# A change to a kernel

A Trainium2 kernel in Tile. Each change is traced through the code before it is run; then its result is given, and at the end why.

## The inputs

From the reference program:

~~~python
D_MODEL = 1024
BATCH = 1
SEQ = 512
DEPTH = 2
GRID_W = 64
CTX_LEN = 256
N_EVEN = (DEPTH + 1) // 2
N_ODD = DEPTH // 2
HEAD_DIM_A = 64
E_A = D_MODEL
HEADS_A = E_A // HEAD_DIM_A
E_B = D_MODEL
LORA_W = 64
LORA_A = 64
SHORT_CONV = 3
E_C = 2 * D_MODEL
CONF_CONV = 31
PROJ_EVEN = 4 * E_A + 4 * E_B
EVEN_SPLITS = [E_A, 2 * E_A, 3 * E_A, 4 * E_A, 4 * E_A + E_B, 4 * E_A + 2 * E_B, 4 * E_A + 3 * E_B]
RMS_EPS = 1e-6
LN_EPS = 1e-5
GN_EPS = 64e-5
kernel_name = "hybrid_rwkv7_shortconv_conformer_dit"
_drawn_inputs = setup_inputs
def setup_inputs(seed: int = 0) -> dict:
    key = jax.random.key(seed)
    ks = iter(jax.random.split(key, 40))
    nrm = lambda shape, s: jax.random.normal(next(ks), shape, jnp.float32) * s
    uni = lambda shape, lo, hi: jax.random.uniform(next(ks), shape, jnp.float32, lo, hi)
    D = D_MODEL
    return {
        "x": nrm((BATCH, SEQ, D), 1.0),
        "c": nrm((BATCH, D), 1.0),
        "ctx": nrm((BATCH, CTX_LEN, D), 1.0),
        "c_ctx": nrm((D,), 1.0),
        "mod_w": nrm((DEPTH, D, 3 * D), 0.5 * D ** -0.5),
        "mod_b": nrm((DEPTH, 3 * D), 0.01),
        "g_pre": 1.0 + nrm((DEPTH, D), 0.02),
        "g_post": 1.0 + nrm((DEPTH, D), 0.02),
        "ev_w_in": nrm((N_EVEN, D, PROJ_EVEN), D ** -0.5),
        "ev_w_out": nrm((N_EVEN, E_A + E_B, D), (E_A + E_B) ** -0.5),
        "ev_mu_rkv": uni((N_EVEN, 3, E_A), 0.0, 1.0),
        "ev_mu_wa": uni((N_EVEN, 2, D), 0.0, 1.0),
        "ev_w0": uni((N_EVEN, 2, E_A), -6.0, -0.5),
        "ev_w1": nrm((N_EVEN, 2, D, LORA_W), D ** -0.5),
        "ev_w2": nrm((N_EVEN, 2, LORA_W, E_A), 0.5 * LORA_W ** -0.5),
        "ev_a0": nrm((N_EVEN, 2, E_A), 0.1),
        "ev_a1": nrm((N_EVEN, 2, D, LORA_A), D ** -0.5),
        "ev_a2": nrm((N_EVEN, 2, LORA_A, E_A), 0.5 * LORA_A ** -0.5),
        "ev_k_k": 0.85 + nrm((N_EVEN, E_A), 0.05),
        "ev_k_a": 1.0 + nrm((N_EVEN, E_A), 0.05),
        "ev_r_k": nrm((N_EVEN, 2, HEADS_A, HEAD_DIM_A), 0.1),
        "ev_lnx_w": 1.0 + nrm((N_EVEN, E_A), 0.02),
        "ev_lnx_b": nrm((N_EVEN, E_A), 0.01),
        "ev_sc_w": nrm((N_EVEN, SHORT_CONV, E_B), SHORT_CONV ** -0.5),
        "od_w_in": nrm((N_ODD, D, 3 * E_C), D ** -0.5),
        "od_dw_w": nrm((N_ODD, CONF_CONV, E_C), CONF_CONV ** -0.5),
        "od_dw_b": nrm((N_ODD, E_C), 0.01),
        "od_ln_w": 1.0 + nrm((N_ODD, E_C), 0.02),
        "od_ln_b": nrm((N_ODD, E_C), 0.01),
        "od_w_out": nrm((N_ODD, E_C, D), E_C ** -0.5),
    }
def setup_inputs(seed=0):
    import zlib
    import numpy as np
    out = dict(_drawn_inputs(seed))
    spreads = {}
    factors = {'mod_b': 3.266,
     'g_pre': 3.867,
     'g_post': 6.965,
     'ev_mu_wa': 3.896,
     'ev_w1': 6.425,
     'ev_w2': 6.448,
     'ev_a0': 7.632,
     'ev_k_k': 22.088,
     'ev_k_a': 2.817,
     'ev_lnx_w': 200.0,
     'ev_lnx_b': 200.0,
     'od_dw_b': 8.0,
     'od_ln_w': 133.541,
     'od_ln_b': 200.0,
     'ctx': 3.237,
     'c_ctx': 7.036}
    for name, (base, spread) in spreads.items():
        noise = np.random.default_rng([zlib.crc32(name.encode()), seed]).standard_normal(out[name].shape)
        drawn = base * np.exp(spread * noise) if base else spread * noise
        out[name] = __import__('jax').numpy.asarray(drawn.astype(out[name].dtype))
    for name, factor in factors.items():
        out[name] = (out[name] * factor).astype(out[name].dtype)
    return out
~~~

## The kernel

This version passes the check below. Parts that the changes do not touch are left out, as marked.

~~~python
import math
from contextlib import ExitStack, nullcontext
import concourse.bass as bass
import concourse.tile as tile
from concourse import mybir
from concourse._compat import with_exitstack
F32 = mybir.dt.float32
F32R = mybir.dt.float32r
AF = mybir.ActivationFunctionType
ALU = mybir.AluOpType
PSUM = bass.MemoryType.PSUM
DRAM = bass.MemoryType.DRAM
P = 128
D = 1024
KT = 8
SEQ = 512
CTX = 256
TOK = CTX + SEQ
NPAIR = 8
CH = 64
NCTX = CTX // CH
NLAT = SEQ // CH
NCH = NCTX + NLAT
# ... lines 24 to 30 left out
PA_ORDER = (((0, 0), (1, 1), (0, 1), (1, 0)),
            ((0, 1), (1, 0), (1, 1), (0, 0)))
HEAVY = ("VBOAN", "ANBV")
STAGE = ("OFPLSH", "OSPLHFC")
# ... lines 35 to 40 stand in the diff
GN_EPS = 64e-5
COLS = ([("c", 8), ("c_ctx", 8)],
        [("g_pre0", 8), ("mod_b0", 24), ("mu_wa", 16), ("mu_rkv", 24), ("w0", 16), ("a0", 16), ("k_k", 8)],
        [("k_a", 8), ("r_k", 16), ("lnx_w", 8), ("lnx_b", 8), ("sc_w", 24), ("mod_b1", 24), ("g_pre1", 8),
# ... lines 45 to 47 left out
def kernel_body(ctx: ExitStack, tc: tile.TileContext, I: dict, out: bass.AP):
    nc = tc.nc
    V, S, G, T = nc.vector, nc.scalar, nc.gpsimd, nc.tensor
    def mm(o, lhsT, rhs, start, stop):
        return T.matmul(o, lhsT, rhs, start=start, stop=stop)
    def mm3(o, ah, al, bh, bl, start, stop):
        T.matmul(o, ah, bh, start=start, stop=False)
        T.matmul(o, ah, bl, start=False, stop=False)
        T.matmul(o, al, bh, start=False, stop=stop)
    cp = ctx.enter_context(tc.tile_pool(name="cp", bufs=1))
    dp = ctx.enter_context(tc.tile_pool(name="dp", bufs=1, space=DRAM))
    def const(name, shape, dt=F32):
        return cp.tile(shape, dt, tag=name, name=name)
    ident = const("ident", [P, P])
    epsr = const("epsr", [P, 3])
    G.memset(epsr[:, 0:1], RMS_EPS)
    G.memset(epsr[:, 1:2], LN_EPS)
    G.memset(epsr[:, 2:3], GN_EPS)
    nc.sync.dma_start(ident, I["ident"])
    colsrc = {
# ... lines 68 to 70 left out
        "lnx_w": I["ev_lnx_w"][0], "lnx_b": I["ev_lnx_b"][0], "sc_w": I["ev_sc_w"][0],
# ... lines 72 to 76 left out
    for gi, grp in enumerate(COLS):
        colt.append(const(f"cols{gi}", [P, sum(n for _, n in grp)]))
        off = 0
        for nm, n in grp:
            colpos[nm] = (gi, off, n)
            off += n
    def col(nm, j, n=1):
        gi, off, _ = colpos[nm]
# ... lines 85 to 89 left out
    modc1 = const("modc1", [P, 24])
    gsc1 = const("gsc1", [P, 8])
    hcol = const("hcol", [P, 80])
# ... lines 93 to 99 stand in the diff
    wo = I["ev_w_out"][0]
    ORDER = list(range(8, 16)) + list(range(8))
    env = {"lo": V}
    def bank(name, tag):
        return ps.tile([P, 512], F32, tag=tag, name=name, bufs=2 if tag in ("at", "zo") else 1)
    def hilo(src, raw, hi, lo, eng=nc.sync):
        if eng:
            eng.dma_start(raw if len(src.shape) == 2 else raw.rearrange("p (k c) -> p k c", c=src.shape[2]), src)
        else:
            raw = src
        S.copy(hi, raw)
        env["lo"].tensor_tensor(out=lo, in0=raw, in1=hi, op=ALU.subtract)
        return hi, lo
    def outproj(m0, tags, ks, held, early=lambda k: (None, None, None)):
        acc = [[bank(f"o{m0 + m}{n}", tags[2 * m + n]) for n in range(2)] for m in range(2)]
        for k in ks:
            y, yr, ws = early(k)
            if y is None:
                y = op.tile([P, 512], F32R, tag="y", name=f"y{m0}_{k}", bufs=4)
# ... lines 119 to 121 left out
            else:
                if yr is None:
                    yr = op.tile([P, 256], F32, tag="yr", name=f"yr{m0}_{k}", bufs=4)
                hilo(ysp[k, :, m0 * P : m0 * P + 2 * P], yr, yh, yl)
            if k not in held:
                if ws is None:
                    ws = [op.tile([P, D], F32, tag="wr", name=f"wr{m0}_{k}", bufs=3)] + [
                        op.tile([P, D], F32R, tag="w", name=f"w{x}{m0}_{k}", bufs=6) for x in "hl"]
                held[k] = hilo(wo[k * P : (k + 1) * P, :], *ws)
            wh, wl = held[k]
            for m in range(2):
                ms = slice(m * P, (m + 1) * P)
                for n in range(2):
                    ns = slice(n * 512, n * 512 + 512)
                    mm3(acc[m][n], yh[:, ms], yl[:, ms], wh[:, ns], wl[:, ns], k == ks[0], k == ks[-1])
        return acc
    l0, rs = ExitStack(), ExitStack()
    flip = {"mm": 0, "at": 0}
    I32 = mybir.dt.int32
    RMAGIC = float(0x5F3759DF - (1 << 22) - (1 << 31))
    def ps_mm(name):
        flip["mm"] ^= 1
        return ps.tile([P, 512], F32, tag=f"mm{flip['mm']}", name=name)
    def ps_at(name):
        return ps.tile([P, 512], F32, tag="at", name=name, bufs=2)
    cvp = l0.enter_context(tc.tile_pool(name="cvp", bufs=1, reuse_waits="tile"))
# ... lines 148 to 154 stand in the diff
    def w(tag, name, dt=F32):
        return wk.tile([P, SIZE.get(tag, 512)], dt, tag=tag, name=name, bufs=NBUF.get(tag, 1))
    def ch3(t, x=CH):
        return t.rearrange("p (c x) -> p c x", x=x)
# ... lines 159 to 161 left out
    G.memset(ones, 1.0)
    omu, hmu, hka, oka = (small(n, [P, k]) for n, k in (("omu", 24), ("hmu", 24), ("hka", 8), ("oka", 8)))
    blk = small("blk", [P, P])
    ctr = small("ctr", [P, P])
    maskE = small("maskE", [P, 2, P])
    scm = small("scm", [P, NLAT * 66])
    sg = small("sg", [P, NLAT, 66])
    cx = small("cx", [P, NLAT, 66])
    Nt = small("Nt", [P, 16, 32])
    ss6 = small("ss6", [P, 16])
    lorl = [[cvp.tile([P, SEQ], F32R, tag=f"{t}{z}", name=f"{t}{z}") for z in range(2)] for t in ("tanhl", "xal")]
    hlat = tuple(hlp.tile([P, KT, SEQ], F32R, tag=t, name=t) for t in ("hlh", "hll"))
    E0 = w("E", "hctx", F32R).rearrange("p (a k c) -> p a k c", a=2, k=KT)
    hch, hcl = E0[:, 0], E0[:, 1]
# ... lines 176 to 183 stand in the diff
    def start():
        for gi, (grp, tag) in enumerate(zip(COLS, ("P", "kk", "kd", "a"))):
            rw = w(tag, f"rows{gi}")
            n_all = 0
            for nm, n in grp:
                src = colsrc[nm]
                while len(src.shape) > 1:
                    src = src.rearrange("a b -> (a b)" if len(src.shape) == 2 else "a b c -> (a b c)")
                nc.scalar.dma_start(rw[n_all : n_all + n, 0:P], src.rearrange("(a b) -> a b", b=P))
                n_all += n
            pt = ps_at(f"rowsT{gi}")
            T.transpose(pt[:, :n_all], rw[:n_all, 0:P], ident[:n_all, :n_all])
# ... lines 196 to 199 left out
        tokt = [w("AR", f"tok{j}") for j in range(6)]
# ... lines 201 to 204 left out
        mws = [E1[:, D * q : D * q + D] for q in range(4)] + [w("X", "mw4"), w("O", "mw5")]
        mp = ps.tile([P, 512], F32, tag="zo", name="mp", bufs=2)
# ... lines 207 to 215 left out
        for j in range(6):
            rs = ss6[:, 8 + j : 9 + j]
# ... lines 218 to 236 left out
        V.tensor_tensor(out=modc0.rearrange("p (q j) b -> p q j b", q=4),
                        in0=mt.rearrange("p (j q x) -> p q j x", j=4, q=4)[:, :, :, 0:2],
                        in1=col("mod_b0", 0, 16).rearrange("p (q j) -> p q j", q=4).unsqueeze(3).to_broadcast([P, 4, 4, 2]),
                        op=ALU.add)
        V.scalar_tensor_tensor(out=gsc0, in0=modc0[:, 8:16, :], scalar=1.0,
                               in1=col("g_pre0", 0, 8).unsqueeze(2).to_broadcast([P, 8, 2]),
                               op0=ALU.add, op1=ALU.mult)
        for (z, n, d0) in ((1, CTX, 1), (0, SEQ, 259)):
            for kt in range(KT):
# ... lines 246 to 248 left out
                else:
                    V.tensor_scalar(out=hv, in0=hv, scalar1=gsc0[:, kt, z : z + 1],
                                    scalar2=modc0[:, kt, z : z + 1], op0=ALU.mult, op1=ALU.add)
                dh_, dl_ = (hch, hcl) if z else hlat
                S.copy(dh_[:, kt, :], hv)
                V.tensor_tensor(out=dl_[:, kt, :], in0=hv, in1=dh_[:, kt, :], op=ALU.subtract)
        V.tensor_scalar(out=omu, in0=col("mu_rkv", 0, 24), scalar1=-1.0, scalar2=1.0, op0=ALU.mult, op1=ALU.add)
        V.tensor_scalar(out=hmu, in0=col("mu_rkv", 0, 24), scalar1=0.5, scalar2=None, op0=ALU.mult)
        V.tensor_scalar(out=hka, in0=col("k_a", 0, 8), scalar1=0.5, scalar2=None, op0=ALU.mult)
        V.tensor_scalar(out=oka, in0=hka, scalar1=-1.0, scalar2=1.0, op0=ALU.mult, op1=ALU.add)
        ho = 0
        for nmh, nh in (("w0", 16), ("a0", 16), ("lnx_w", 8), ("lnx_b", 8), ("sc_w", 24)):
# ... lines 261 to 264 left out
    def start_w1():
        w1 = []
        for x, tags in (("w", ("tmp", "tmp")), ("a", ("tmp", "r_"))):
            w1.append([w(t, f"{x}1{b}").rearrange("p (k z r) -> p k z r", k=4, z=2) for b, t in enumerate(tags)])
            for b in range(2):
                for z in range(2):
                    nc.sync.dma_start(w1[-1][b][:, :, z, :],
                                        I[f"ev_{x}1"][0, z, 512 * b : 512 * b + 512].rearrange("(k p) r -> p k r", p=P))
        nc.sync.dma_start(blk, I["blk"])
# ... lines 274 to 282 stand in the diff
        pwc = ps_at("pwc")
        for kt in range(KT):
            h1 = hp[kt][:, 1:771]
            dh = w("AR", f"dh{kt}")[:, 0:770]
            G.tensor_tensor(out=dh, in0=hp[kt][:, 0:770], in1=hp[kt][:, 2:772], op=ALU.add)
            V.scalar_tensor_tensor(out=dh, in0=dh, scalar=0.5, in1=h1, op0=ALU.mult, op1=ALU.subtract)
            for (zi, pl) in ((0, pwl), (1, pal)):
                xw = E1[:, (2 * kt + zi) % 4 * D : (2 * kt + zi) % 4 * D + 770]
                V.scalar_tensor_tensor(out=xw, in0=dh, scalar=col("mu_wa", zi * 8 + kt), in1=h1,
                                       op0=ALU.mult, op1=ALU.add)
                lhs = w1[zi][kt // 4][:, kt % 4].rearrange("p a b -> p (a b)")
                mm(pl, lhs, xw[:, 258:770], kt == 0, kt == KT - 1)
                mm(pwc[:, zi * CTX : (zi + 1) * CTX], lhs, xw[:, 0:CTX], kt == 0 and zi == 0, kt == KT - 1 and zi == 1)
        S.activation(lorc[0], pwc[:, 0:CTX], AF.Tanh)
        S.copy(lorc[1], pwc[:, CTX : 2 * CTX])
        for i, pl in enumerate((pwl, pal)):
            t, th = w("tmp", f"lor{i}"), w("tmp", f"lorh{i}", F32R)
            S.activation(t, pl, AF.Copy if i else AF.Tanh)
            S.copy(th, t)
            for z in range(2):
                rows, hr, lr = (slice(64 * x, 64 * x + 64) for x in (z, i, 1 - i))
                S.copy(lorl[i][z][hr], th[rows])
                V.tensor_tensor(out=lorl[i][z][lr], in0=t[rows], in1=th[rows], op=ALU.subtract)
    def lo_for(nm):
        env["lo"] = G if nm == "k0" or nm[:-1] in POOL_SPLIT else V
    def w_half(src, name):
        raw = wp.tile([P, 512], F32, tag="wr", name="wr" + name, bufs=2)
        hi, lo = (wp.tile([P, 512], F32R, tag="w" + x, name=f"w{x}{name}", bufs=3) for x in "hl")
        return hilo(src, raw, hi, lo)
    def load_w(cb, name):
        lo_for(name)
        src = w_in[:, cb * P : (cb + 1) * P].rearrange("(k p) c -> p k c", p=P)
# ... lines 315 to 320 left out
    def shifted(pl, res, p, which):
        j, n = which * 8 + p, pl.shape[1]
        S.activation(res, pl, AF.Copy, scale=omu[:, j : j + 1])
        V.scalar_tensor_tensor(out=res[:, 1:n], in0=pl[:, 0 : n - 1], scalar=hmu[:, j : j + 1],
                               in1=res[:, 1:n], op0=ALU.mult, op1=ALU.add)
        V.scalar_tensor_tensor(out=res[:, 0 : n - 1], in0=pl[:, 1:n], scalar=hmu[:, j : j + 1],
                               in1=res[:, 0 : n - 1], op0=ALU.mult, op1=ALU.add)
    def project(p, which, rc=None):
        nm = "rkv"[which] + str(p)
# ... lines 330 to 336 left out
        flip["at"] ^= 1
        tag = ("cg", "yb")[flip["at"]]
# ... lines 339 to 341 left out
    def state(lat, x):
        ps_ = [x] if lat else [2 * x, 2 * x + 1]
        m = SEQ // len(ps_)
        return {"lat": lat, "nm": ("l" if lat else "c") + str(x), "p": x,
                "parts": [(p, slice(j * m, (j + 1) * m)) for j, p in enumerate(ps_)]}
    def prep_ctx(b):
        st = state(False, b)
        for which in (1, 2):
            st["rkv"[which]] = t = w("rkv"[which] + "_", "rkv"[which] + st["nm"])
            for p, cs in st["parts"]:
                project(p, which, t[:, cs])
# ... lines 353 to 359 stand in the diff
            st["rkv"[which]] = t
        nc.sync.dma_start(st["H"], h0d[p])
        return st
# ... lines 363 to 368 left out
    def rsqrt(y, hx, u):
        V.tensor_scalar(out=y.bitcast(I32), in0=hx.bitcast(I32), scalar1=-0.5, scalar2=RMAGIC, op0=ALU.mult, op1=ALU.add)
        for _ in range(3):
# ... lines 372 to 374 left out
    def light(st, an=None):
# ... lines 376 to 381 left out
    def light0(st):
        lat, nm, parts = st["lat"], st["nm"], st["parts"]
        k_, r_ = st["k"], st.get("r")
        if lat:
# ... lines 386 to 393 left out
            for i in range(2):
                rows = slice(64 * i, 64 * i + 64)
# ... lines 396 to 403 left out
        def low_(i, z, name):
            pl = ps_at(name)
            if lat:
                rows = slice(64 * i, 64 * i + 64)
                mm(pl, lwh[:, i, z, :], lorl[i][z], True, False)
                mm(pl, lwl[rows, z, :], lorl[i][z][rows], False, True)
            else:
                rows = slice(64 * z, 64 * z + 64)
# ... lines 412 to 414 left out
        sq = w("tmp", "sq" + nm)
        for p, cs in parts:
# ... lines 417 to 421 left out
        rw = w("rnq", "rnq" + nm)
        rq, hx, ru = (rw[:, 16 * i : 16 * i + 16] for i in range(3))
        V.tensor_scalar(out=hx, in0=ct.rearrange("p (a b) -> p a b", b=32)[:, :, 0], scalar1=1e-24, scalar2=0.5,
                        op0=ALU.max, op1=ALU.mult)
# ... lines 426 to 429 left out
        for p, cs in parts:
# ... lines 431 to 437 left out
    def buf(tag, st, z=0):
        key = (tag, st["lat"], st["p"] % 2, z)
        if key not in bufs:
            if tag == "E" and not st["lat"]:
                t = E1[:, st["p"] % 2 * 2 * D : st["p"] % 2 * 2 * D + 2 * D]
            else:
                t = w(tag, "%s%d%d%d" % key)
            bufs[key] = t.rearrange("p (h q x) -> p h q x", h=2, q=16) if tag == "E" else ch3(t, P)
        return bufs[key]
    def lightz(st, z):
        lat, nm, parts, low, kk = (st[x] for x in ("lat", "nm", "parts", "low", "kk"))
        k_, r_, bon = st["k"], st.get("r"), st.get("bon")
        pl = low(0, z, f"lw{nm}{z}")
        for p, cs in parts:
# ... lines 452 to 456 left out
        for p, cs in parts:
# ... lines 458 to 464 left out
        S.activation(cumf, cumf, AF.Exp, scale=-0.5 * KAPPA)
        PC = w(f"PC{z}", f"PC{nm}{z}")
# ... lines 467 to 469 left out
        for p, cs in parts:
            V.tensor_scalar(out=kd[:, cs], in0=a[:, cs], scalar1=hka[:, p : p + 1], scalar2=oka[:, p : p + 1],
                            op0=ALU.mult, op1=ALU.add)
        V.tensor_tensor(out=kd, in0=kd, in1=k_, op=ALU.mult)
        if lat:
            p = st["p"]
            bt = w("tmp", "bt" + nm) if z else bon
            G.tensor_scalar(out=bt, in0=kd, scalar1=col("r_k", 8 * z + p), scalar2=None, op0=ALU.mult)
            if z:
                G.tensor_tensor(out=bon, in0=bon, in1=bt, op=ALU.add)
                G.tensor_tensor(out=bon, in0=bon, in1=r_, op=ALU.mult)
        V.scalar_tensor_tensor(out=a, in0=a, scalar=1.0, in1=kk, op0=ALU.add, op1=ALU.mult)
        AR = ch3(w("AR", f"AR{nm}{z}"), P)
        BK = ch3(w("BK", f"BK{nm}{z}"), P)
        kka, ba, kdc, Pr, iPr = ch3(kk), ch3(a), ch3(kd), cum, iP
        if z:
            Pr, iPr = Pr[:, ::-1, :], iP[:, ::-1, :]
            kka, ba = kka[:, :, ::-1], ba[:, :, ::-1]
        if not lat:
            for hs in (slice(0, 64), slice(64, 128)):
                V.memset(AR[hs, :, 64 - hs.start : 128 - hs.start], 0.0)
                V.scalar_tensor_tensor(out=AR[hs, :, hs], in0=kka[hs], scalar=-1.0, in1=Pr[hs, :, 0:CH],
                                       op0=ALU.mult, op1=ALU.mult)
        else:
            V.scalar_tensor_tensor(out=AR[:, :, 0:CH], in0=kka, scalar=-1.0, in1=Pr[:, :, 0:CH],
# ... lines 495 to 509 stand in the diff
            for gi, (z, g) in enumerate(PA_ORDER[lat]):
                with anchored(an, ha[gi]):
                    AR, BK = st["AR"][z], st["BK"][z]
                    u0 = z * NLAT + 4 * g
                    if not lat:
                        pa_ = ps_at(f"pa{nm}{z}{g}")
                        for c in range(4):
                            mm(pa_[:, c * P : c * P + P], BK[:, 4 * g + c, :], AR[:, 4 * g + c, :], True, True)
                        V.tensor_tensor(out=E[:, :, u0 : u0 + 4, :], in0=pa_.rearrange("p (c h x) -> p h c x", c=4, h=2),
                                        in1=maskE[:, z, 0:CH].unsqueeze(1).unsqueeze(1).to_broadcast([P, 2, 4, CH]),
                                        op=ALU.mult)
                        continue
                    pas = [ch3(ps_at(f"pa{nm}{z}{g}{h}"), P) for h in range(2)]
                    for c in range(4):
                        for h in range(2):
                            hs = slice(64 * h, 64 * h + 64)
                            mm(pas[h][:, c, :], BK[hs, 4 * g + c, :], AR[hs, 4 * g + c, :], True, True)
                    for h in range(2):
                        V.tensor_tensor(out=E[:, h, u0 : u0 + 4, :], in0=pas[h],
                                        in1=maskE[:, z : z + 1, :].to_broadcast([P, 4, P]), op=ALU.mult)
        def pb():
            for z, g in ((0, 0), (1, 1), (0, 1), (1, 0)):
                pb = ps_at(f"pb{nm}{z}{g}")
                for c in range(4):
# ... lines 534 to 549 stand in the diff
                pb = ps_at("pbon" + nm)
                mm(pb, blk, bon, True, True)
                V.scalar_tensor_tensor(out=bon, in0=pb, scalar=0.5, in1=v_, op0=ALU.mult, op1=ALU.mult)
        st["po"] = po
        for x in HEAVY[lat]:
            {"A": pa, "B": pb, "N": nt, "V": pv, "O": po}[x]()
    def solve(st):
        nm, E = st["nm"], st["E"]
        Xt = w("X", "X" + nm)
        X = Xt.rearrange("p (a b) -> p a b", b=32)
        Yt = w("Y", "Y" + nm)
        Y = Yt.rearrange("p (a b) -> p a b", b=16)
        tmp = w("xtmp", "xtmp" + nm)[:, 0:256]
        nc.sync.dma_start(Y, I["unit"])
        V.transpose(X.rearrange("p (r s) t -> p t r s", r=2),
                    Nt.rearrange("p q t -> p t q").unsqueeze(2).to_broadcast([P, 32, 2, 16]))
        for i in range(31, 0, -1):
            c0 = i // 2
            m = 16 - c0
            tv = tmp[:, : i * m].rearrange("p (a b) -> p a b", b=m)
            V.tensor_tensor(out=tv, in0=X[:, :i, i : i + 1].to_broadcast([P, i, m]),
                            in1=Y[:, i : i + 1, c0:].to_broadcast([P, i, m]), op=ALU.mult)
            V.tensor_tensor(out=Y[:, :i, c0:], in0=Y[:, :i, c0:], in1=tv, op=ALU.add)
        R1 = Nt
# ... lines 574 to 633 stand in the diff
        for j, z, c in jz:
            if i == 0:
                h_ = V.tensor_scalar(out=Hn[:, j, z, :], in0=u4[:, j, z, :], scalar1=pc(j, z, i), scalar2=None, op0=ALU.mult)
            else:
                h_ = V.scalar_tensor_tensor(out=Hn[:, j, z, :], in0=u4[:, j, z, :], scalar=pc(j, z, i),
# ... lines 639 to 654 stand in the diff
    def chain_lat(st, i):
        nm, p = st["nm"], st["p"]
        UV, E, BKt, AR, PC = st["UV"], st["E"], st["BKt"], st["AR"], st["PC"]
        uh, nch = uhs[0], NLAT
        if i == 0:
            st["HP"] = scale_H(st, st["H"], 0)
# ... lines 661 to 715 stand in the diff
        proj(wt, pz, hlat)
        g = cvp.tile([P, SEQ], F32, tag="gz", name=f"g{nm}{p}")
        S.activation(g, pz, AF.Tanh, scale=0.5)
        V.scalar_tensor_tensor(out=g, in0=g, scalar=1.0, in1=pz, op0=ALU.add, op1=ALU.mult)
# ... lines 720 to 740 stand in the diff
        V.scalar_tensor_tensor(out=oT, in0=po, scalar=hc("lnx_w", p), in1=st["bon"], op0=ALU.mult, op1=ALU.add)
        V.scalar_tensor_tensor(out=oT, in0=oT, scalar=hc("lnx_b", p), in1=gz, op0=ALU.add, op1=ALU.mult)
        (nc.gpsimd if p == 7 else nc.sync).dma_start(ysp[p], oT)
    def fill(p):
        project(p, 0)
        gz = gate(p, 24, "za")
        nc.sync.dma_start(psp[p, 3], gz)
    def after(anchor):
        return tc.issue_after(anchor) if anchor is not None else nullcontext()
    def conv_branch(p, an=None):
# ... lines 751 to 756 left out
        S.copy(cg, pcg)
# ... lines 758 to 761 left out
        V.tensor_tensor(out=cx[:, :, 1:65], in0=ch3(pxb), in1=ch3(cg), op=ALU.mult)
        yb = cvp.tile([P, SEQ], F32, tag="yb", name=f"yb{p}")
        S.activation(ch3(yb), cx[:, :, 0:64], AF.Copy, scale=hc("sc_w", p))
        for j in (1, 2):
            V.scalar_tensor_tensor(out=ch3(yb), in0=cx[:, :, j : j + 64], scalar=hc("sc_w", 8 * j + p),
                                   in1=ch3(yb), op0=ALU.mult, op1=ALU.add)
# ... lines 768 to 771 left out
        V.tensor_tensor(out=yb, in0=pbg, in1=yb, op=ALU.mult)
        with after(anchors[3]):
            gz = gate(p, 56, "zb")
        G.tensor_tensor(out=yb, in0=yb, in1=gz, op=ALU.mult)
# ... lines 776 to 778 left out
    first = hp, start_w1()
# ... lines 780 to 785 left out
    def modulate():
# ... lines 787 to 792 left out
        src = I["mod_w"][0, :, 2048 + c0 : 2560 + c0] if q == 0 else I["mod_w"][1, :, (q - 1) * D + c0 : (q - 1) * D + c0 + 512]
# ... lines 794 to 799 left out
    def modulated(u, anchor):
# ... lines 801 to 807 left out
        dst, bias = (gate0[:, j0 : j0 + 4], col("mod_b0", 16 + j0, 4)) if q == 0 else (
            modc1[:, 8 * q - 8 + j0 : 8 * q - 4 + j0], col("mod_b1", 8 * q - 8 + j0, 4))
        V.tensor_tensor(out=dst, in0=mq[:, 0:4], in1=bias, op=ALU.add)
# ... lines 811 to 837 left out
    for s in range(12):
        st = sts[s]
# ... lines 840 to 849 left out
        for x in STAGE[s >= 4]:
# ... lines 851 to 865 left out
            elif x == "C":
                conv_branch(s - 3, st["anchor"])
                if s == 10:
                    rs.close()
                    op = rs.enter_context(tc.tile_pool(name="op", bufs=1, reuse_waits="tile", side="right"))
# ... lines 871 to 909 left out
    with ExitStack() as l1:
# ... lines 911 to 974 left out
        lq = rs.enter_context(tc.tile_pool(name="lq", bufs=1, reuse_waits="tile", side="right"))
# ... lines 976 to 985 left out
        V.tensor_tensor(out=dfl, in0=dfw, in1=dfh, op=ALU.subtract)
# ... lines 987 to 998 left out
        for n in range(4):
            ws = {}
            for part, tag in ((1, "wa"), (0, "wb")):
                for kt in range(0, KT, 2):
                    c0 = part * EC + n * 512
                    src = w1_in[kt * P : (kt + 2) * P, c0 : c0 + 512].rearrange("(a p) c -> p a c", p=P)
# ... lines 1005 to 1009 left out
            for m in range(4):
# ... lines 1011 to 1028 left out
                px = [bank(f"px{n}{m}{s}", "zo") for s in range(2)]
# ... lines 1030 to 1060 left out
        for j in range(16):
            c0 = 2 * EC + j * P
            src = w1_in[:, c0 : c0 + P].rearrange("(k p) c -> p k c", p=P)
# ... lines 1064 to 1068 left out
            zt = lt("a", f"zt{j}")
# ... lines 1070 to 1084 left out
        for n in range(2):
# ... lines 1086 to 1093 left out
            for j in range(16):
                if j % 2 == 0:
                    src = w2[j * P : (j + 2) * P, sl].rearrange("(a p) c -> p a c", p=P)
# ... lines 1097 to 1100 left out
            for m in range(4):
# ... lines 1102 to 1106 left out
                S.activation(junk, acc[m], AF.Square, accum_out=ssq[:, n : n + 1])
                if n == 0:
                    V.tensor_tensor(out=sv, in0=acc[m], in1=gn, op=ALU.mult)
                    V.tensor_scalar(out=ssq[:, 2:3], in0=ssq[:, 0:1], scalar1=1.0 / D, scalar2=RMS_EPS,
                                    op0=ALU.mult, op1=ALU.add)
# ... lines 1112 to 1115 left out
                for q, u in enumerate((sv, t)):
                    xo = xres[m][:, q * 512 : q * 512 + 512]
                    V.scalar_tensor_tensor(out=xo, in0=u, scalar=ssq[:, 3:4], in1=xo, op0=ALU.mult, op1=ALU.add)
                    (nc.sync, nc.scalar)[q].dma_start(out[0, m * P : (m + 1) * P, q * 512 : q * 512 + 512], xo)
    rs.close()
def _consts():
    import numpy as np
    f = np.float32
    ident = np.eye(P, dtype=f)
# ... lines 1125 to 1127 left out
    i = np.arange(64)[:, None]
    j = np.arange(64)[None, :]
    m = np.zeros((P, 2, P), f)
    for half in range(2):
# ... lines 1132 to 1141 stand in the diff
    unit = (np.arange(32)[None, :, None] == 2 * np.arange(16)[None, None, :] + lane % 32 // 16).astype(f)
    n = NDFT
    t = np.arange(64)
    q = np.arange(31)
# ... lines 1146 to 1164 left out
    return {"ident": ident, "blk": blk, "ctr": ident - blk / f(64), "maskE": m, "scm": scm, "unit": unit,
            "dfw": np.concatenate([fwd.T, fwd.T], 0).astype(f), "dft": ker.T.astype(f).copy(),
            "dbe": dbe.astype(f), "dinv": inv.T.astype(f).copy()}
# ... lines 1168 to 1170 left out
def kernel(**inputs):
    import numpy as _np
    import concourse.bacc as _bacc
# ... lines 1174 to 1180 stand in the diff
    for name, a in every.items():
        a = _np.ascontiguousarray(a)
        arrays[f"in_{name}_dram"] = a
# ... lines 1184 to 1189 left out
~~~

## The check

Each version is built for the chip and then run in the instruction-level simulator with its race detector on. The run must end, and the outputs must be finite and agree with the reference within bounds. A version can fail by a data race, a semaphore race, a deadlock, NaN or inf, wrong values, a read of memory that it has not written, or a refusal by the build. The simulator fills memory that was never written with NaN and refuses most reads of bytes that still belong to an earlier tile. Tile gives a tile its slot at its first write; tiles of one tag take their slots in the order in which the code first writes them, while other ready work may be reordered; a deadlock over slots is found when the kernel is built. The race detector takes semaphore waits and drains, with what follows from them, as order. Queue order serves between TensorE's matmuls and transposes, except in the row-tile case below; on another engine it does not order a compute instruction's write after an earlier compute instruction's read, whatever the distance. It also counts as data races, when nothing orders them, two engines on one PSUM bank and 32-partition quadrant, reads included; two matmuls from different row tiles of one tiling mode into one bank and quadrant; and two Pool instructions in which different Q7 cores both read or both write the same 16 partitions, the cores being counted from each operand's start partition. A wait on an engine's compute instruction covers its earlier compute instructions. Most reads of SBUF or PSUM bytes last written under another tensor's name are refused, padding included.

## Change 1, to the kernel above

~~~diff
--- before.py
+++ after.py
@@ -35,6 +35,7 @@
 MOD_POINT = (0, 1, 2, 3, 6, 8, 12, 12)
 FILL_R = (0, 0, 2, 3, 4, 4, 4, 4)
 FILL_Z = (0, 1, 1, 1, 3, 3, 3, 3)
+ZR = (slice(0, 64), slice(64, 128))
 KAPPA = math.exp(-0.5)
 RMS_EPS = 1e-6
 LN_EPS = 1e-5
@@ -93,7 +94,7 @@
     ysp = dp.tile([16, P, SEQ], F32, tag="ysp", name="ysp")
     psp = dp.tile([NPAIR, 4, P, SEQ], F32, tag="psp", name="psp")
     x1d = dp.tile([4, P, D], F32, tag="x1d", name="x1d")
-    h0d = dp.tile([NPAIR, P, 2, P], F32, tag="h0d", name="h0d")
+    h0d = dp.tile([NPAIR, P, 2, CH], F32, tag="h0d", name="h0d")
     gvd = dp.tile([2, D], F32, tag="gvd", name="gvd")
     ps = ctx.enter_context(tc.tile_pool(name="ps", bufs=1, space=PSUM))
     w_in = I["ev_w_in"][0]
@@ -148,7 +149,7 @@
     hlp = rs.enter_context(tc.tile_pool(name="hlp", bufs=1, reuse_waits="tile", side="right"))
     wp = rs.enter_context(tc.tile_pool(name="wp", bufs=2, reuse_waits="tile", side="right"))
     wk = l0.enter_context(tc.tile_pool(name="wk", bufs=1, reuse_waits="tile"))
-    NBUF = {"tmp": 3, "bon": 3, "AR": 6, "BK": 2, "BKt": 4, "UV": 2, "E": 2, "PC0": 4, "PC1": 4, "rnq": 2,
+    NBUF = {"tmp": 3, "bon": 3, "AR": 6, "BK": 2, "BKt": 4, "UV": 4, "E": 2, "PC0": 4, "PC1": 4, "rnq": 2,
             "H": 2}
     SIZE = {"AR": D, "BK": D, "BKt": D, "UV": D, "O": D, "X": D, "E": 4 * D, "P": 528, "H": 256, "HP": 256,
             "h0": 256, "lw": 256, "PC0": 8, "PC1": 8, "rnq": 48, "xtmp": 256}
@@ -176,8 +177,6 @@
     E1 = w("E", "ectx")
     G.memset(sg[:, :, 0:66:65], 0.0)
     uhs = [ps.tile([P, 512], F32, tag=f"uh{i}", name=f"uh{i}") for i in range(2)]
-    for u in uhs:
-        V.memset(u, 0.0)
     half = {}
     def hc(nmh, j):
         return hcol[:, half[nmh] + j : half[nmh] + j + 1]
@@ -274,9 +273,6 @@
         nc.sync.dma_start(ctr, I["ctr"])
         nc.sync.dma_start(maskE, I["maskE"])
         nc.sync.dma_start(scm, I["scm"])
-        zt = w("xtmp", "zt")
-        G.memset(zt, 0.0)
-        nc.sync.dma_start(h0d.rearrange("j p z x -> p j (z x)"), zt.unsqueeze(1).to_broadcast([P, NPAIR, 2 * P]))
         return w1
     def lora(hp, w1):
         pwl, pal = (ps.tile([P, 512], F32, tag="zo", name=n, bufs=2) for n in ("pwl", "pal"))
@@ -353,7 +349,7 @@
         return st
     def prep_lat(p):
         st = state(True, p)
-        st["H"] = w("h0", f"h0_{p}").rearrange("p (z x) -> p z x", z=2)
+        st["H"] = w("h0", f"h0_{p}")[:, 0:P].rearrange("p (z x) -> p z x", z=2)
         for which in (1, 2, 0):
             t = w("rkv"[which] + "_", "rkv"[which] + st["nm"])
             nc.sync.dma_start(t, psp[p, which])
@@ -495,15 +491,17 @@
                                    op0=ALU.mult, op1=ALU.mult)
             Pi = Pr[:, :, 1:65]
             V.tensor_tensor(out=AR[:, :, CH:], in0=ch3(r_), in1=Pi[:, :, ::-1] if z else Pi, op=ALU.mult)
-        V.scalar_tensor_tensor(out=BK[:, :, 0:CH], in0=ba, scalar=0.5, in1=iPr, op0=ALU.mult, op1=ALU.mult)
-        V.tensor_tensor(out=BK[:, :, CH:], in0=kdc, in1=iPr[:, :, ::-1] if z else iPr, op=ALU.mult)
+        V.scalar_tensor_tensor(out=BK[:, :, ZR[z]], in0=ba, scalar=0.5, in1=iPr, op0=ALU.mult, op1=ALU.mult)
+        V.tensor_tensor(out=BK[:, :, ZR[1 - z]], in0=kdc, in1=iPr[:, :, ::-1] if z else iPr, op=ALU.mult)
         st["AR"].append(AR)
         st["BK"].append(BK)
+    def hq(t, rs):
+        return t[rs].rearrange("p (h c) x -> p h c x", h=2)
     def heavy(st, an=None):
         ha = (None,) * 4 if an is None else HEAVY_AFTER[an["lat"]]
         lat, nm = st["lat"], st["nm"]
         v_ = st["v"]
-        UV = buf("UV", st)
+        UV = [buf("UV", st, z) for z in range(2)]
         E = buf("E", st)
         st["UV"], st["E"], st["BKt"] = UV, E, [buf("BKt", st, z) for z in range(2)]
         def pa():
@@ -534,16 +532,19 @@
                     st["last"] = T.transpose(pb[:, c * P : (c + 1) * P], st["BK"][z][:, 4 * g + c, :], ident).ins
                 S.copy(st["BKt"][z][:, 4 * g : 4 * g + 4, :], ch3(pb, P))
         def nt():
-            for h in range(2):
+            for z in range(2):
                 for b in range(2):
-                    bs = slice(32 * b, 32 * b + 32)
-                    S.copy(Nt[64 * h + 32 * b : 64 * h + 32 * b + 32], E[bs, h, :, bs])
+                    rs = slice(64 * z + 32 * b, 64 * z + 32 * b + 32)
+                    S.copy(hq(Nt, rs), E[rs, :, z * NLAT : (z + 1) * NLAT, 32 * b : 32 * b + 32])
         def pv():
             for g in range(2):
                 pv = ps_at(f"pv{nm}{g}")
                 for c in range(4):
-                    mm(pv[64:128, c * P : (c + 1) * P], v_[:, (4 * g + c) * CH : (4 * g + c + 1) * CH], ctr, True, True)
-                S.copy(UV[64:128, 4 * g : 4 * g + 4, :], pv[64:128].rearrange("p (c x) -> p c x", x=P))
+                    for z in range(2):
+                        mm(pv[ZR[1 - z], c * P : (c + 1) * P], v_[:, (4 * g + c) * CH : (4 * g + c + 1) * CH], ctr,
+                           True, True)
+                for z in range(2):
+                    S.copy(UV[z][ZR[1 - z], 4 * g : 4 * g + 4, :], ch3(pv[ZR[1 - z]], P))
         def po():
             if lat:
                 bon = st["bon"]
@@ -574,60 +575,59 @@
         R2 = Yt.rearrange("p (a b) -> p a b", b=32)
         V.transpose(R1.rearrange("p q (c r) -> p c r q", r=2), Y.rearrange("p (a b) c -> p c a b", a=2))
         V.transpose(R2, R1)
-        Gs = N12 = Xt[:, 0:512].rearrange("p (a b) -> p a b", b=32)
-        S.copy(N12[64:96], E[0:32, 1, :, 32:64])
-        for h in range(2):
+        Gs = Xt[:, 0:512].rearrange("p (a b) -> p a b", b=32)
+        for z in range(2):
             for b in range(2):
-                bs = slice(32 * b, 32 * b + 32)
-                S.copy(E[bs, h, :, bs], R1[64 * h + 32 * b : 64 * h + 32 * b + 32])
+                rs = slice(64 * z + 32 * b, 64 * z + 32 * b + 32)
+                S.copy(E[rs, :, z * NLAT : (z + 1) * NLAT, 32 * b : 32 * b + 32], hq(R1, rs))
         pg = px = uhs[1]
-        for h in range(2):
-            r1, r2 = slice(64 * h, 64 * h + 32), slice(64 * h + 32, 64 * h + 64)
-            for q in range(16):
-                lh = N12[64:96, q, :] if h else E[0:32, 0, q, 32:64]
-                mm(pg[r2, q * 32 : q * 32 + 32], lh, R2[r1, q, :], True, True)
-            S.copy(Gs[r2], ch3(pg[r2], 32))
-        for h in range(2):
-            r1, r2 = slice(64 * h, 64 * h + 32), slice(64 * h + 32, 64 * h + 64)
-            for q in range(16):
-                mm(px[r1, q * 32 : q * 32 + 32], Gs[r2, q, :], R1[r2, q, :], True, True)
-            S.copy(E[0:32, h, :, 32:64], ch3(px[r1], 32))
-    def two(t, ca, cb):
-        lo, hi = min(ca, cb), max(ca, cb)
-        return t[:, lo : hi + 1 : hi - lo, :]
+        top = [slice(64 * z, 64 * z + 32) for z in range(2)]
+        low = [slice(64 * z + 32, 64 * z + 64) for z in range(2)]
+        for q in range(16):
+            for z in range(2):
+                mm(pg[low[z], q * 32 : q * 32 + 32], E[top[z], q // 8, z * NLAT + q % 8, 32:64], R2[top[z], q, :],
+                   True, True)
+        for z in range(2):
+            S.copy(Gs[low[z]], ch3(pg[low[z]], 32))
+        for q in range(16):
+            for z in range(2):
+                mm(px[top[z], q * 32 : q * 32 + 32], Gs[low[z], q, :], R1[low[z], q, :], True, True)
+        for z in range(2):
+            S.copy(E[top[z], :, z * NLAT : (z + 1) * NLAT, 32:64], hq(ch3(px, 32), top[z]))
     def chain_ctx(st, i):
         UV, E, BKt, AR, PC = (st[x] for x in ("UV", "E", "BKt", "AR", "PC"))
         nm, b, uh, H = st["nm"], st["p"], uhs[0], st.get("H")
         Hn = w("H", f"H{nm}_{i}").rearrange("p (j z x) -> p j z x", j=2, z=2)
         st["H"] = Hn
         zo = ps.tile([P, 512], F32, tag="zo", name=f"zo{nm}_{i}", bufs=2)
-        z4 = zo.rearrange("p (j z x) -> p j z x", j=2, z=2)
         jz = [(j, z, 4 * j + (3 - i if z else i)) for j in range(2) for z in range(2)]
-        for j, z, c in jz:
-            first, last = j == 0 and z == 0, j == 1 and z == 1
+        def at(t, rows, j, h):
+            return t[rows, j * P + CH * h : j * P + CH * h + CH]
+        for j in range(2):
             for h in range(2):
-                hs = slice(64 * h, 64 * h + 64)
-                if i:
-                    mm(z4[0:64, j, z, hs], AR[z][:, c, hs], H[:, j, z, :], first and h == 0, False)
-                e_ = mm(z4[0:64, j, z, hs], E[64:128, h, z * NLAT + c, :], UV[64:128, c, hs],
-                   i == 0 and first and h == 0, last and h == 1)
-        Zs = cx.rearrange("p c x -> p (c x)")[0:64, 0:512]
-        S.copy(Zs, zo[0:64])
-        Z4 = Zs.rearrange("p (j z x) -> p j z x", j=2, z=2)
+                for z in range(2):
+                    c = jz[2 * j + z][2]
+                    e_ = mm(at(zo, ZR[z], j, h), E[ZR[1 - z], h, z * NLAT + c, :], UV[z][ZR[1 - z], c, ZR[h]],
+                            j == 0 and h == 0, i == 0 and j == 1 and h == 1)
+        if i:
+            for j in range(2):
+                for h in range(2):
+                    for z in range(2):
+                        c = jz[2 * j + z][2]
+                        mm(at(zo, ZR[z], j, h), AR[z][ZR[h], c, ZR[h]], H[ZR[h], j, z, :], False, j == 1 and h == 1)
+        Zs = cx.rearrange("p c x -> p (c x)")[:, 0:256]
+        S.copy(Zs, zo[:, 0:256])
+        for j in range(2):
+            for h in range(2):
+                for z in range(2):
+                    mm(at(uh, ZR[z], j, h), E[ZR[z], h, z * NLAT + jz[2 * j + z][2], :], at(Zs, ZR[z], j, h), True, True)
+        for z in range(2):
+            u_ = S.copy(UV[z][ZR[z]].rearrange("p (j c) x -> p j c x", j=2)[:, :, 3 - i if z else i, :],
+                        ch3(uh[ZR[z], 0:256], P))
+        u4 = uh[:, 256:512].rearrange("p (j z x) -> p j z x", j=2, z=2)
         for j, z, c in jz:
             for h in range(2):
-                hs = slice(64 * h, 64 * h + 64)
-                mm(z4[64:128, j, z, hs], E[0:64, h, z * NLAT + c, :], Z4[:, j, z, hs], True, True)
-        src = z4[64:128]
-        if i >= 2:
-            src = src[:, :, ::-1, :]
-        lo, hi = min(i, 3 - i), max(i, 3 - i)
-        u_ = S.copy(UV[0:64].rearrange("p (j c) x -> p j c x", j=2)[:, :, lo : hi + 1 : hi - lo, :], src)
-        u4 = uh[:, 0:256].rearrange("p (j z x) -> p j z x", j=2, z=2)
-        for j, z, c in jz:
-            for h in range(2):
-                hs = slice(64 * h, 64 * h + 64)
-                mm(u4[hs, j, z, :], BKt[z][:, c, hs], UV[:, c, hs], True, True)
+                mm(u4[ZR[h], j, z, :], BKt[z][:, c, ZR[h]], UV[z][:, c, ZR[h]], True, True)
         def pc(j, z, i):
             q = 4 * (1 - j if z else j) + i
             return PC[z][:, q : q + 1]
@@ -639,16 +639,15 @@
                                        in1=st["HP"][:, j, z, :], op0=ALU.mult, op1=ALU.add)
         st.setdefault("anc", []).append([e_.ins, u_.ins, h_.ins])
         if i == NCTX - 1:
-            for hs in (slice(0, 64), slice(64, 128)):
-                for j in range(2):
-                    nc.sync.dma_start(h0d[2 * b + j, hs, :, hs], Hn[hs, j])
+            for j in range(2):
+                nc.sync.dma_start(h0d[2 * b + j], Hn[:, j])
         else:
             st["HP"] = w("HP", f"HP{nm}_{i}").rearrange("p (j z x) -> p j z x", j=2, z=2)
             for j in range(2):
                 for z in range(2):
                     S.activation(st["HP"][:, j, z, :], Hn[:, j, z, :], AF.Copy, scale=pc(j, z, i + 1))
     def scale_H(st, H, i):
-        t = w("HP", f"HP{st['nm']}_{i}").rearrange("p (z x) -> p z x", z=2)
+        t = w("HP", f"HP{st['nm']}_{i}")[:, 0:P].rearrange("p (z x) -> p z x", z=2)
         for z in range(2):
             S.activation(t[:, z, :], H[:, z, :], AF.Copy, scale=st["PC"][z][:, i : i + 1])
         return t
@@ -661,55 +660,44 @@
             st["O"] = buf("O", {"lat": True, "p": 0})
         H, HP = st["H"], st["HP"]
         cs = (i, nch - 1 - i)
+        O = st["O"]
         zo = ps.tile([P, 2, P], F32, tag="zo", name=f"zo{nm}_{i}", bufs=2)
+        hz = [(h, z) for h in range(2) for z in range(2)]
+        for h, z in hz:
+            m0_ = mm(zo[ZR[z], 0, ZR[h]], E[ZR[1 - z], h, z * nch + cs[z], 0:CH], UV[z][ZR[1 - z], cs[z], ZR[h]],
+                     h == 0, False)
+        st.setdefault("anchor", []).append(m0_.ins)
+        for x in range(2):
+            for h, z in hz:
+                mm(zo[ZR[z], x, ZR[h]], AR[z][ZR[h], cs[z], ZR[x]], H[ZR[h], z, :], False, False)
+        Zs = O[:, 4 + i % 2, :]
+        S.copy(Zs, zo[:, 0, :])
+        for h, z in hz:
+            mm(uh[ZR[z], ZR[h]], E[ZR[z], h, z * nch + cs[z], 0:CH], Zs[ZR[z], ZR[h]], True, True)
         for z in range(2):
-            c = cs[z]
-            m_ = mm(zo[:, z, :], AR[z][:, c, :], H[:, z, :], z == 0, False)
-            if z == 0:
-                st.setdefault("anchor", []).append(m_.ins)
-                m0_ = m_
-            for h in range(2):
-                mm(zo[0:64, z, 64 * h : 64 * h + 64], E[64:128, h, z * nch + c, 0:CH],
-                   UV[64:128, c, 64 * h : 64 * h + 64], False, z == 1 and h == 1)
-        Zs = st["O"][0:64, 2 * (i % 2) : 2 * (i % 2) + 2, :]
-        S.copy(Zs, zo[0:64])
-        for z in range(2):
-            for h in range(2):
-                mm(uh[0:64, z * P + 64 * h : z * P + 64 * h + 64], E[0:64, h, z * nch + cs[z], 0:CH],
-                   Zs[:, z, 64 * h : 64 * h + 64], True, True)
-        uv = uh[0:64, 0:256].rearrange("p (z x) -> p z x", x=P)
-        if cs[1] < cs[0]:
-            uv = uv[:, ::-1, :]
-        u_ = S.copy(two(UV[0:64], *cs), uv)
+            u_ = S.copy(UV[z][ZR[z], cs[z], :], uh[ZR[z], 0:P])
         h_ = None
         if i < nch - 1:
             for z in range(2):
-                c = cs[z]
                 for h in range(2):
-                    hs = slice(64 * h, 64 * h + 64)
-                    o = 256 + z * P + 64 * h
-                    mm(uh[hs, o : o + 64], BKt[z][:, c, hs], UV[:, c, hs], True, True)
-            Hn = w("H", f"H{nm}_{i}").rearrange("p (z x) -> p z x", z=2)
+                    o = 256 + z * CH
+                    mm(uh[ZR[h], o : o + CH], BKt[z][:, cs[z], ZR[h]], UV[z][:, cs[z], ZR[h]], True, True)
+            Hn = w("H", f"H{nm}_{i}")[:, 0:P].rearrange("p (z x) -> p z x", z=2)
             for z in range(2):
-                h_ = V.scalar_tensor_tensor(out=Hn[:, z, :], in0=uh[:, 256 + z * P : 256 + (z + 1) * P],
-                                       scalar=PC[z][:, i : i + 1], in1=HP[:, z, :], op0=ALU.mult, op1=ALU.add)
+                h_ = V.scalar_tensor_tensor(out=Hn[:, z, :], in0=uh[:, 256 + z * CH : 256 + (z + 1) * CH],
+                                            scalar=PC[z][:, i : i + 1], in1=HP[:, z, :], op0=ALU.mult, op1=ALU.add)
             st["H"] = Hn
             if i < nch - 2:
                 st["HP"] = scale_H(st, Hn, i + 1)
         st.setdefault("anc", []).append([x.ins for x in (m0_, u_, h_) if x is not None])
-        for z in range(2):
-            c = cs[z]
-            for h in range(2):
-                hs = slice(64 * h, 64 * h + 64)
-                mm(zo[64:128, z, hs], E[:, h, z * nch + c, CH:], UV[:, c, hs], False, z == 1 and h == 1)
-        src = zo[64:128]
-        if cs[1] < cs[0]:
-            src = src[:, ::-1, :]
-        dst = two(st["O"][64:128], *cs)
+        for h, z in hz:
+            mm(zo[ZR[z], 1, ZR[h]], E[:, h, z * nch + cs[z], CH:], UV[z][:, cs[z], ZR[h]], False, h == 1)
         if i < nch // 2:
-            S.copy(dst, src)
+            for z in range(2):
+                S.copy(O[ZR[1 - z], i, :], zo[ZR[z], 1, :])
         else:
-            V.tensor_tensor(out=dst, in0=src, in1=dst, op=ALU.add)
+            o = O[:, nch - 1 - i, :]
+            V.tensor_tensor(out=o, in0=zo[:, 1, :], in1=o, op=ALU.add)
     def gate(p, cb, nm):
         wt = load_w(cb + p, f"{nm}{p}")
         pz = ps_mm(f"p{nm}{p}")
@@ -720,21 +708,19 @@
         return g
     def finish(st):
         p, Osb = st["p"], st["O"]
-        O3 = Osb[64:128].rearrange("p c (h x) -> p (c h) x", x=CH)
+        O2 = Osb[:, 0:4, :]
+        O3 = O2.rearrange("p c (h x) -> p (c h) x", x=CH)
         sq = w("tmp", f"osq{p}")
         rw = wk.tile([P, 32], F32, tag="orq", name=f"orq{p}")
-        rq = wk.tile([P, 16], F32, tag="orr", name=f"orr{p}")
-        for b in range(2):
-            S.activation(sq[64 * b : 64 * b + 64], O3[:, 8 * b : 8 * b + 8, :], AF.Square)
+        S.activation(sq, O2.rearrange("p c x -> p (c x)"), AF.Square)
         V.tensor_reduce(rw[:, 0:8], ch3(sq), mybir.AxisListType.X, ALU.add)
         V.tensor_scalar(out=rw[:, 0:8], in0=rw[:, 0:8], scalar1=0.5 / CH, scalar2=0.5 * GN_EPS, op0=ALU.mult, op1=ALU.add)
         rsqrt(rw[:, 8:16], rw[:, 0:8], rw[:, 16:24])
-        for b in range(2):
-            S.copy(rq[64:128, 8 * b : 8 * b + 8], rw[64 * b : 64 * b + 64, 8:16])
-        V.tensor_tensor(out=O3, in0=O3, in1=rq[64:128, 0:16].unsqueeze(2).to_broadcast([64, 16, CH]), op=ALU.mult)
+        V.tensor_tensor(out=O3, in0=O3, in1=rw[:, 8:16].unsqueeze(2).to_broadcast([P, 8, CH]), op=ALU.mult)
         po = ps.tile([P, 512], F32, tag="zo", name=f"po{p}", bufs=2)
-        for c in range(NLAT):
-            T.transpose(po[:, c * CH : (c + 1) * CH], Osb[64:128, c, :], ident[64:128, 64:128])
+        for c in range(4):
+            for r, t in ((ZR[1], c), (ZR[0], 7 - c)):
+                T.transpose(po[:, t * CH : (t + 1) * CH], Osb[r, c, :], ident[r, r])
         gz = w("tmp", f"gz{p}")
         nc.sync.dma_start(gz, psp[p, 3])
         oT = st["bon"]
@@ -1132,10 +1118,10 @@
         r = slice(64 * half, 64 * half + 64)
         m[r, 0, :64] = i < j
         m[r, 0, 64:] = i <= j
-    m[:64, 1, :64] = i < j
-    m[:64, 1, 64:] = 63 - i >= j
-    m[64:, 1, :64] = i > 63 - j
-    m[64:, 1, 64:] = i >= j
+    m[64:, 1, :64] = i < j
+    m[64:, 1, 64:] = 63 - i >= j
+    m[:64, 1, :64] = i > 63 - j
+    m[:64, 1, 64:] = i >= j
     scm = np.ones((P, NLAT * 66), f)
     scm[:, ::66] = 0
     lane = np.arange(P)[:, None, None]
@@ -1174,7 +1160,7 @@
     import concourse.tile as _tile
     from concourse import mybir as _mybir
     from concourse.bass_utils import run_bass_kernel_spmd as _run
-    nc = _bacc.Bacc("TRN2", target_bir_lowering=False, num_devices=1)
+    nc = _bacc.Bacc("TRN2", target_bir_lowering=False, num_devices=1, dynamic_dma_scratch_size=8192)
     arrays, aps = {}, {}
     every = {name: _np.ascontiguousarray(inputs[name]) for name in _INS}
     every.update(_consts())
~~~

### Trace

1. Hunks in order.
- `ZR` names partition halves 0:64 and 64:128.
- `h0d` shrinks to [8, P, 2, 64].
- `NBUF["UV"]` goes from 2 to 4, each slot 4 KiB per partition.
- The `V.memset` of `uh0` and `uh1` is removed.
- `zt` and the zero DMA into `h0d` are removed.
- `st["H"]` becomes [P, 2, 64].
- `BK` halves swap for z=1.
- `hq` is added; `UV` becomes two tiles per state.
- `nt` reads `E` on partitions 64z+32b; `pv` writes both halves of an `at` bank.
- `solve`: `N12` goes; `pg` and `px` matmuls alternate z inside bank `uh1`.
- `chain_ctx`: `zo` and `uh0` are written from alternating row halves.
- The `h0d` store is whole; `scale_H` narrows to 128 columns.
- `chain_lat`: the same layout; `Zs` moves to `O[:, 4 + i % 2]`, output to `O[:, 0:4]`.
- `finish`: one Square, no `rq`; transposes into `po` alternate row halves.
- `maskE` z=1 halves swap.
- `dynamic_dma_scratch_size=8192` is passed to the builder.

2. Space. `UV` grows by two slots of 1024 fp32, 8192 bytes per partition. `orr` (16 fp32, 64 bytes) goes. The Trainium skill's SBUF page gives the descriptor scratch as 16 KiB; a scratch of 8192 bytes would return 8192 bytes, matching the growth. The full total cannot be formed, since some lines that allocate tiles are left out. `buf` keys for `UV` are (lat, p % 2, z): eight keys over four slots, where before four keys shared two. `BKt` has the same eight over four. The ratio of keys to slots is unchanged.

3. Removed clears. Does anything read `uh0`, `uh1` or `h0d` unwritten?
- `chain_lat`: `mm(uh[ZR[z], ZR[h]], ...)` covers 128 partitions by columns 0:128; the copy reads `uh[ZR[z], 0:P]`. The H matmuls cover columns 256:384 on both halves; the reads are 256:320 and 320:384.
- `chain_ctx`: `at(uh, ...)` covers columns 0:256, `u4` covers 256:512.
- `uh1`: `pg[low[z]]` and `px[top[z]]` are written over 512 columns before their copies.
- `h0d[2b + j]` takes all of `Hn[:, j]`, [P, 2, 64], for b = 0..3.
Every read has a writer.

4. `UV`, `Nt`, `O`. `pv` fills `UV[z][ZR[1 - z]]` for chunks 0..7. The chain fills `UV[z][ZR[z], cs[z]]` before the full-height reads at the same chunk. `nt` writes `Nt` on partitions 0, 32, 64, 96, all 16 q. `O[ZR[1], i]` and `O[ZR[0], i]` are written for i = 0..3; at i = 4 the add targets `O[:, 3]`, at i = 7 `O[:, 0]`. At i = 4, z=0 has chunk 4 on partitions 0:64, and slot 3 there holds z=1's chunk 7 − 3 = 4. `finish` maps `(ZR[0], 7 - c)` to match. The data flow agrees.

5. Accumulation bits in `chain_lat`'s `zo`. Order `hz` is (0,0), (0,1), (1,0), (1,1). Start is set for h = 0: once on quadrants 0–1, once on 2–3. The h = 1 matmuls write columns 64:128 with clear bits and overwrite. The x = 0 matmuls add; x = 1 overwrites columns 128:256; the last group adds there. `chain_ctx` starts at `j == 0 and h == 0`, once per half. Does the builder object to `stop` being set twice or after a mid-group read? The Trainium skill does not say.

6. Row tiles, the rule. The Trainium skill's PSUM page states that different row tiles may not access one bank at the same time and that two such writes of one tiling mode to one bank and quadrant raise the collision. Queue order does not serve across row tiles of one tiling mode in one bank and quadrant. Only a semaphore wait or an explicit drain, with what follows from them, separates two such writes of one tiling mode. Each run of TensorE instructions is therefore listed as (row start, output quadrants).

7. `pv`: K = 128 rows for both z, one row tile, different output halves. No cross-row pair exists.

8. `solve`, bank `uh1`, 32 by 32 tiles.
- `pg`: row 0 to quadrant 1, row 64 to quadrant 3.
- `px`: row 32 to quadrant 0, row 96 to quadrant 2.
Each quadrant sees one row tile, for q = 0, 8 and 15 alike, and on the next solve too. By bank and quadrant this closes.

9. `chain_ctx`, trip i = 0, bank `zo`, K = 64, M = 64. z=0: `E[ZR[1]]`, row 64, output `ZR[0]`. z=1: row 0, output `ZR[1]`. Each output half has one row tile. `S.copy(Zs, ...)` follows. The `uh0` matmuls use row `ZR[z]` to output `ZR[z]`, again one per half. The `u4` matmuls use K = 128 and wait on the `UV` copies. Trip 0 closes.

10. `chain_ctx`, trip i = 1. The first loop ends with (row 64 to quadrants 0–1) and (row 0 to quadrants 2–3). The block under `if i:` follows on TensorE:
`mm(at(zo, ZR[z], j, h), AR[z][ZR[h], c, ZR[h]], H[ZR[h], j, z, :], ...)`.
The row tile is now 64h, the output `ZR[z]`:
- j0 h0 z0: row 0 to quadrants 0–1, columns 0:64
- j0 h0 z1: row 0 to quadrants 2–3
- j0 h1 z0: row 64 to quadrants 0–1, columns 64:128
- j0 h1 z1: row 64 to quadrants 2–3
The first and third are both 64 by 64, come from row tiles 0 and 64, and write the same bank and quadrants.

11. What could order them? Both read `AR[0]` and `H`. `AR` was finished in `lightz`. `H[:, j, z, :]` comes from one VectorE instruction per (j, z) over all 128 partitions in trip 0, which depends on no matmul of trip 1. No ScalarE or VectorE instruction reads `zo` until `S.copy(Zs, zo[:, 0:256])`, after both loops. No manual dependency or wait is printed, and `mm` is a bare `T.matmul`. The first of the four also accumulates on columns 0:64 that row tile 64 wrote in the first loop. In the passing code this product used `AR[z][:, c, hs]` with K = 128, a different tiling mode from the K = 64 `E` product, so it offers no cover. Between two TensorE instructions Tile gives queue order only. The pair is unordered, and trips 2 and 3 repeat it.

12. `chain_lat` holds the same pattern from i = 0: `mm(zo[ZR[z], x, ZR[h]], AR[z][ZR[h], cs[z], ZR[x]], H[ZR[h], z, :], ...)` sends rows 0 and 64 into quadrants 0–1 two instructions apart.

13. `finish`: `T.transpose(po[:, t * CH : ...], Osb[r, c, :], ident[r, r])` alternates row 64 (columns 0:64) and row 0 (columns 448:512) at c = 0, both over 128 output partitions of one bank. Both wait on the single `O3` multiply and nothing lies between them. This is a third such pair.

14. Two-input VectorE operands: `zo[:, 1, :]` with `o`, and `O3` with `rw[:, 8:16]`, all start at partition 0; the add has one PSUM input. The half-shifting `S.copy(O[ZR[1 - z], ...], zo[ZR[z], ...])` stays on ScalarE with 64-aligned starts. Within a trip ScalarE alone reads `zo` for i < 4. `uh0` is read by ScalarE, written by TensorE after the `UV` copies, then read by VectorE, a chain held by data.

15. Weighing. Unwritten reads and accumulation bits close on the printed lines; the full space total and the flags do not. A refusal by the build over the scratch size or the flags is possible but rests on nothing printed. The cross-row writes of steps 10 to 13 occur on every schedule unless Tile adds a wait between TensorE instructions, which the printed code does not request. The first should be met in `chain_ctx` at i = 1 in bank `zo`. The forecast is a data race by PSUM bank conflict.

Verdict before the run: it fails with a data race (chance of passing: 17 in 100).

### Result

The version failed with a data race.

~~~text
PsumBankConflict: PSUM bank conflict (core 0): PE WRITE(zoc0_1_1863) and the earlier PE WRITE(zoc0_1_1863) both use PSUM bank 4, partitions 0-31, and nothing orders them: the earlier instruction is PE instruction #812 and engine PE is only synchronized with PE instructions through #808. PSUM collision: two Tensor Engine matmuls from different row tiles (stationary operands at SBUF partitions 0 and 64, tiling mode 64x64) write the same PSUM bank quadrant (partitions 0-63 and 0-63) without ordering. The PE array runs different row tiles of one tiling mode concurrently; on trn2 this is NRT error 1004 (PSUM_COLLISION) at 4 or more fp32 columns per matmul and silently wrong sums at 1-2 columns.
Prior Instruction I-1872 :  PE Matmult wait:S[DVE_49]>=318 out=[dt.float32@zoc0_1_1863_set:[[512, 64], [1, 64]]] in=[dt.float32@Hc0_0_1824_set:[[256, 64], [1, 64]], dt.float32@ARc00_924_set+128:[[1024, 64], [1, 64]]] start_tensor_calc=False stop_tensor_calc=False tile_size=(64, 64) tile_position=(0, 0) 
Current Instruction I-1874 :  PE Matmult out=[dt.float32@zoc0_1_1863_set+64:[[512, 64], [1, 64]]] in=[dt.float32@Hc0_0_1824_set+16384:[[256, 64], [1, 64]], dt.float32@ARc00_924_set+65728:[[1024, 64], [1, 64]]] start_tensor_calc=False stop_tensor_calc=False tile_size=(64, 64) tile_position=(64, 0) 
~~~

## Why change 1 failed

Another version passed the same check. Against the failing version (the hunks that bear on the fault; 7 others are left out):

~~~diff
--- before.py
+++ after.py
@@ -614,17 +618,17 @@
                 for h in range(2):
                     for z in range(2):
                         c = jz[2 * j + z][2]
-                        mm(at(zo, ZR[z], j, h), AR[z][ZR[h], c, ZR[h]], H[ZR[h], j, z, :], False, j == 1 and h == 1)
-        Zs = cx.rearrange("p c x -> p (c x)")[:, 0:256]
+                        mm(at(zo, ZR[z], j, h), AR[z][:, c, ZR[h]], H[:, j, z, :], False, j == 1 and h == 1)
+        Zs, uz = cx.rearrange("p c x -> p (c x)")[:, 0:256], zo[:, 256:512]
         S.copy(Zs, zo[:, 0:256])
         for j in range(2):
             for h in range(2):
                 for z in range(2):
-                    mm(at(uh, ZR[z], j, h), E[ZR[z], h, z * NLAT + jz[2 * j + z][2], :], at(Zs, ZR[z], j, h), True, True)
+                    mm(at(uz, ZR[z], j, h), E[ZR[z], h, z * NLAT + jz[2 * j + z][2], :], at(Zs, ZR[z], j, h), True, True)
         for z in range(2):
             u_ = S.copy(UV[z][ZR[z]].rearrange("p (j c) x -> p j c x", j=2)[:, :, 3 - i if z else i, :],
-                        ch3(uh[ZR[z], 0:256], P))
-        u4 = uh[:, 256:512].rearrange("p (j z x) -> p j z x", j=2, z=2)
+                        ch3(uz[ZR[z]], P))
+        u4 = uh[:, 0:256].rearrange("p (j z x) -> p j z x", j=2, z=2)
         for j, z, c in jz:
             for h in range(2):
                 mm(u4[ZR[h], j, z, :], BKt[z][:, c, ZR[h]], UV[z][:, c, ZR[h]], True, True)
~~~

The message names tile `zoc0_1`, the `zo` bank of `chain_ctx` at trip i = 1, and the line
`mm(at(zo, ZR[z], j, h), AR[z][ZR[h], c, ZR[h]], H[ZR[h], j, z, :], False, j == 1 and h == 1)`.
I-1872 is j0 h0 z0: tile position (0, 0), columns 0:64. I-1874 is j0 h1 z0: position (64, 0), output offset +64. The `H` offset 16384 is 64 × 256, partition 64. The `AR` offset 65728 is 64 × 1024 + 128 + 64: partition 64, chunk 1, columns 64:128. Both are 64x64 and write partitions 0–63 of bank 4. I-1872 waits on VectorE, I-1874 carries no wait, so only queue order lies between them.

The rule stands in the message and in the Trainium skill's "PSUM — Partial Sum Buffer": different row tiles of one tiling mode must not write one bank and quadrant at once, even at disjoint columns. The two agree.

The original kernel and the repair both use `AR[z][:, c, ...]` with `H[:, j, z, :]`, all 128 rows, one row tile. The zeros of `V.memset(AR[hs, :, 64 - hs.start : 128 - hs.start], 0.0)` cancel the other head, so the sum is the same. This cures the pair. With 64 fp32 columns per matmul, a chip would raise error 1004 where the two overlap.

The trace in hindsight. Steps 10 and 11 decided it: they named the first and third matmul under `if i:`, the pair the message reports, at trip 1 in `zo`. The recount found a false step, which does not touch the verdict: step 14 calls the `uh0` chain "held by data". In `chain_lat` the matmul into `uh[ZR[h], o : o + CH]` at z = 0, h = 1 needs only the z = 0 copy into `UV[0]`, yet it writes partitions 64:128 of the bank, which the z = 1 copy reads; the order there comes from Tile's serializing of two engines on one bank, not from data. The doubts of steps 2 and 5, over the scratch size, the space total that rested on left-out lines, and repeated `stop` flags, are settled for the builder: the version was built and reached the simulator. The further pairs of steps 12 and 13 were not reached in this run; by its hunks left out above, the passing version has neither, using 128-row `AR` operands in `chain_lat` and full transposes `T.transpose(po[:, c * P : (c + 1) * P], Osb[:, c, :], ident)` in `finish`.

To carry over. When a change cuts a matmul's contraction from 128 rows to 64-row halves such as `AR[z][ZR[h], ...]`, list each matmul's operand start partition against its output bank and quadrants. Two row tiles of one tiling mode that reach the same bank and quadrant collide unless a semaphore wait that covers the earlier one, or an explicit drain, lies between them, whatever columns they write.
